# A change to a kernel

A Trainium2 kernel in raw Bass. Each change is traced through the code before it is run; then its result is given, and at the end why.

## The inputs

From the reference program:

~~~python
D_MODEL = 1024
BATCH = 1
SEQ = 512
DEPTH = 1
CTX_LEN = 256
GRID_W = 64
NORM_EPS = 1e-6
SGU_WIDTH = 1024
SGU_GROUPS = 8
SGU_GROUP_DIM = SGU_WIDTH // SGU_GROUPS
CHUNK = 128
TINY_DIM = 64
ATTN_BLOCK = 128
ROPE_BASE = 10000.0
NA_HEADS = 16
NA_HEAD_DIM = 32
NA_WIDTH = NA_HEADS * NA_HEAD_DIM
NA_ROWS = 8
NA_COLS = 16
N_EXPERTS = 64
TOP_K = 8
EXPERT_FF = 256
SHARED_FF = 256
ROUTE_SCALE = 2.5
EXPERT_BLOCK = 128
COL_U = 0
COL_V = COL_U + SGU_WIDTH
COL_TQ = COL_V + SGU_WIDTH
COL_TK = COL_TQ + TINY_DIM
COL_TV = COL_TK + TINY_DIM
COL_NQ = COL_TV + TINY_DIM
COL_NK = COL_NQ + NA_WIDTH
COL_NV = COL_NK + NA_WIDTH
COL_GA = COL_NV + NA_WIDTH
COL_GB = COL_GA + D_MODEL
IN_WIDTH = COL_GB + D_MODEL
N_META = 16
EPS = 1e-6
MLA_HEADS = 8
MLA_Q_LORA = 384
MLA_KV_LORA = 256
MLA_NOPE = 64
MLA_ROPE = 32
MLA_V = 64
MLA_QK = MLA_NOPE + MLA_ROPE
RET_HEADS = 8
RET_DK = 64
RET_DV = 128
PEER_HEADS = 8
PEER_NKEYS = 128
PEER_EXPERTS = PEER_NKEYS * PEER_NKEYS
PEER_DQ = 128
def setup_inputs(seed=0):
    out = dict(first_inputs(seed))
    for name, value in second_inputs(seed + 1).items():
        if name != "x":
            out[name + "_2"] = value
    return out
def setup_inputs(seed=0):
    import zlib
    import numpy as np
    out = dict(_drawn_inputs(seed))
    spreads = {}
    factors = {'b_in': 3.289,
     'sgu_ln_b': 3.394,
     'na_rpb': 4.235,
     'g_q_lora_2': 7.46,
     'g_kv_lora_2': 6.015,
     'g_qk_q_2': 7.764,
     'g_qk_k_2': 7.53,
     'g_ret_gn_2': 23.98,
     'g_ffn_2': 7.199}
    for name, (base, spread) in spreads.items():
        noise = np.random.default_rng([zlib.crc32(name.encode()), seed]).standard_normal(out[name].shape)
        drawn = base * np.exp(spread * noise) if base else spread * noise
        out[name] = __import__('jax').numpy.asarray(drawn.astype(out[name].dtype))
    for name, factor in factors.items():
        out[name] = (out[name] * factor).astype(out[name].dtype)
    return out
~~~

## The kernel

This version passes the check below. Parts that the changes do not touch are left out, as marked.

~~~python
from contextlib import ExitStack
import concourse.bass as bass
from concourse import mybir
ALU = mybir.AluOpType
ACT = mybir.ActivationFunctionType
F32 = mybir.dt.float32
F32R = mybir.dt.float32r
U32 = mybir.dt.uint32
AX = mybir.AxisListType.X
P = 128
S, D = 512, 1024
T = S // P
# ... lines 13 to 19 left out
MH, MNOPE, MROPE, MV = 8, 64, 32, 64
# ... lines 21 to 41 left out
        self.sem, self.base = sem, 0
    def at(self, n):
        return self.base + n
class Core:
# ... lines 46 to 53 left out
    def sb(self, name, shape, dt=F32, high=False):
# ... lines 55 to 63 left out
        if high:
            at, free_to = self.top - size, self.top
            for a, b in sorted(self.held, reverse=True):
# ... lines 67 to 85 left out
    def hold(self, t, part):
# ... lines 87 to 108 left out
def hold_clock(nc, bank, left, right, times=8):
    for _ in range(times):
        nc.tensor.matmul(bank, left, right, start=True, stop=True)
# ... lines 112 to 222 left out
def normalise(core, sources, width, out, begin=None):
# ... lines 224 to 260 left out
def turn(core, jobs, loads=(), begin=None):
# ... lines 262 to 316 left out
def norm_turned(core, sources, width, dst, spans, begin=None, first=None):
# ... lines 318 to 327 left out
    turn(core, jobs, begin=begin)
    core.drop(xn)
class Halves:
    def __init__(self, core, raw, name, hi=None, lo=None):
# ... lines 332 to 338 left out
        self.core, shape = core, [P, self.NW, size]
# ... lines 340 to 366 left out
def project(core, blocks, halve=(), side=None, ring=None, then=(), second_from=0):
# ... lines 368 to 381 left out
    units = [(b, u) for b, (_, us) in enumerate(blocks) for u in us]
    side = side or {}
    def beside(name, b):
# ... lines 385 to 392 left out
        before = [n for n, (ub, _) in enumerate(units) if ub == b][-1] + 1
# ... lines 394 to 398 left out
    with core.psum("ps_unit", [P, NP, W_BLOCK], F32) as ps, nc.Block() as block:
        @block.sync
        def _(sp):
            for b, src in enumerate([src for src, _ in blocks] + list(then[:NW])):
# ... lines 403 to 406 left out
                for piece in beside("sp", b):
                    piece(sp, lambda b: evicted(sp, b))
        @block.tensor
        def _(pe):
            for n, (b, (pairs, rows, cols, _, _)) in enumerate(units):
# ... lines 412 to 429 left out
                if n == len(units) - 1 or units[n + 1][0] != b:
                    for piece in beside("pe", b):
                        piece(pe, lambda b: evicted(pe, b))
        def write_out(eng, name, halve_block, halve_chunk):
# ... lines 434 to 438 left out
                if i == min(3, first_chunks):
                    halve_block(0, 1)
                if i == first_chunks and len(blocks) > 1:
                    halve_block(1, 0)
                    halve_block(1, 1)
                if i < len(chunks):
                    halve_chunk(i)
            for b in range(len(blocks)):
                if b and b + 1 < len(blocks):
                    halve_block(b + 1, 0)
                    halve_block(b + 1, 1)
                pieces = beside(name, b)
                for n, (ub, (_, rows, cols, e, evacuate)) in enumerate(units):
                    if ub == b and e == name:
                        eng.wait_ge(mm.sem, b_mm + n + 1)
                        evacuate(ps[0:rows, n % NP, 0:cols], link).then_inc(out[name].sem, 1)
                        if pieces:
                            pieces.pop(0)(eng, link, ready)
                for piece in pieces:
                    piece(eng, link, ready)
        @block.scalar
        def _(act):
            def high_chunk(i):
                x, k = chunks[i]
                nc.scalar.activation(x.hi[:, k, :], x.raw[:, k, :], ACT.Copy).then_inc(x_hi_done.sem, 1)
            def high(b, half):
                ring.wait_fetched(act, start + b, half)
                nc.scalar.activation(half_of(w_hi, b, half), half_of(w, b, half), ACT.Copy).then_inc(w_hi_done.sem, 1)
            write_out(act, "act", high, high_chunk)
        @block.vector
        def _(dve):
            def low_chunk(i):
                x, k = chunks[i]
                dve.wait_ge(x_hi_done.sem, b_xh + i + 1)
                nc.vector.tensor_tensor(x.lo[:, k, :], x.raw[:, k, :], x.hi[:, k, :].bitcast(F32), ALU.subtract) \
                    .then_inc(x_lo_done.sem, 1)
            def low(b, half):
                dve.wait_ge(w_hi_done.sem, b_wh + 2 * b + half + 1)
                nc.vector.tensor_tensor(half_of(w_lo, b, half), half_of(w, b, half),
                                        half_of(w_hi, b, half).bitcast(F32), ALU.subtract) \
                    .then_inc(w_lo_done.sem, 1)
            write_out(dve, "dve", low, low_chunk)
    ring.start += len(blocks)
    ring.ahead = len(then[:NW])
    mm.base += len(units)
    w_hi_done.base += 2 * len(blocks)
    w_lo_done.base += 2 * len(blocks)
    x_hi_done.base += len(chunks)
    x_lo_done.base += len(chunks)
    for e in out:
        out[e].base += outs_before(len(units), e)
    if own:
        ring.close()
def features_unit(x, k_chunks, m, n, engine, evacuate):
    def pairs(w_hi, w_lo):
        both = []
        for k in range(k_chunks):
            hi, lo = w_hi[:, k, m * P:(m + 1) * P], w_lo[:, k, m * P:(m + 1) * P]
            both += [(hi, x.hi[:, k, n]), (hi, x.lo[:, k, n]), (lo, x.hi[:, k, n])]
        return both
    return pairs, P, n.stop - n.start, engine, evacuate
def tokens_unit(x, k_chunks, tok, cols, engine, evacuate, c0=0):
    def pairs(w_hi, w_lo):
        both = []
        for k in range(k_chunks):
            hi, lo = w_hi[:, k, c0:c0 + cols], w_lo[:, k, c0:c0 + cols]
            both += [(x.hi[:, k, tok], hi), (x.hi[:, k, tok], lo), (x.lo[:, k, tok], hi)]
        return both
    return pairs, tok.stop - tok.start, cols, engine, evacuate
def joined(core, x):
    nc = core.nc
    with nc.Block() as block:
        @block.vector
        def _(dve):
            nc.vector.tensor_tensor(x.raw[:], x.hi[:].bitcast(F32), x.lo[:].bitcast(F32), ALU.add)
    core.drop(x.hi)
def rope(nc, link, x1, x2, cos, sin, o1, o2, tmp):
    nc.vector.tensor_tensor(tmp[0], x1, cos, ALU.mult)
    nc.vector.tensor_tensor(tmp[1], x2, sin, ALU.mult)
    nc.vector.tensor_tensor(tmp[2], x2, cos, ALU.mult)
# ... lines 519 to 525 stand in the diff
    GROUPS, R = U // G, G * dv
    FAR_TILES = max(len(u[7]) for u in units)
    WIDE = max(u[2] + u[4] for u in units)
    B, V = (3 if G > 1 else 2), 2 * G
    s, pr = core.sb("scores", [P, B, WIDE]), core.sb("probs", [P, B, WIDE])
    prT = core.sb("probsT", [P, V, S + FAR_TILES * P])
    low = core.sb("minima", [P, B])
    ones, inv = core.sb("ones", [P, dv]), core.sb("inv_sums", [R, P])
    zero = core.sb("zero", [P, 1])
    scored, low_done, exped, turned = (core.sig(n) for n in ("scored", "maxed", "exped", "probs_turned"))
    near_by, far_by = ([core.sig(f"{n}_out_dve"), core.sig(f"{n}_out_act")] for n in ("near", "far"))
    valued, group_out, ones_done = core.sig("valued"), core.sig("group_out"), core.sig("ones_done")
    chain = core.sig("dve_chain")
    sigs = (scored, low_done, exped, turned, valued, group_out, ones_done)
    bs, bl, be, bt, bv, bo, b1 = (x.base for x in sigs)
    b_near, b_far = [x.base for x in near_by], [x.base for x in far_by]
    ident = core.ident
    with (core.psum("ps_s", [P, 2, 2 * S], F32) as ps_s, core.psum("ps_ptn", [P, 2, S], F32) as ps_ptn,
          core.psum("ps_ptf", [P, S], F32) as ps_ptf, core.psum("ps_o", [P, S], F32) as ps_o, nc.Block() as block):
        def wait_near(eng, n):
            eng.wait_ge(near_by[n % 2].sem, b_near[n % 2] + n // 2 + 1)
        def wait_far(eng, n):
            eng.wait_ge(far_by[1 - n % 2].sem, b_far[1 - n % 2] + n // 2 + 1)
        def wait_slot(eng, n):
            eng.wait_ge(turned.sem, bt + n + 1)
            if n >= V:
                eng.wait_ge(valued.sem, bv + n // G - 1)
        @block.gpsimd
        def _(pool):
            if beside:
                beside(pool)
        @block.tensor
        def _(pe):
            def score(n):
                q, kn, near, kf, far, _, _, _ = units[n]
                if n >= 2:
                    pe.wait_ge(low_done.sem, bl + n - 1)
                nc.tensor.matmul(ps_s[:, n % 2, S - near:S], q, kn, start=True, stop=True)
                nc.tensor.matmul(ps_s[:, n % 2, S:S + far], q, kf, start=True, stop=True).then_inc(scored.sem, 1)
            def turn_probs(n):
                _, _, near, _, _, _, _, vf = units[n]
                pe.wait_ge(exped.sem, be + n + 1)
                if n >= 2:
                    wait_near(pe, n - 2)
                if n >= 1:
                    wait_far(pe, n - 1)
                for i in range(near // P):
                    nc.tensor.transpose(ps_ptn[:, n % 2, i * P:(i + 1) * P], pr[:, n % B, i * P:(i + 1) * P], ident[:])
                for i, v in enumerate(vf):
                    rows = v.shape[0]
                    last = nc.tensor.transpose(ps_ptf[0:rows, i * P:(i + 1) * P],
                                               pr[:, n % B, near + i * P:near + i * P + rows], ident[:])
                last.then_inc(turned.sem, 1)
            def value(g):
                first = g * G
                for n in range(first, first + G):
                    wait_near(pe, n)
                    wait_far(pe, n)
                if g >= 1:
                    pe.wait_ge(group_out.sem, bo + g)
                total = len(units[first][6]) + len(units[first][7])
                for lo in (0, P):
                    for i in range(total):
                        for n in range(first, first + G):
                            v = (units[n][6] + units[n][7])[i]
                            rows, i0 = v.shape[0], n % G * dv
                            last = nc.tensor.matmul(ps_o[i0:i0 + dv, lo:lo + P], v if lo == 0 else ones[0:rows, :],
# ... lines 593 to 603 stand in the diff
            value(GROUPS - 1)
        def near_copy(n):
            near = units[n][2]
            return prT[:, n % V, 0:near], ps_ptn[:, n % 2, 0:near]
        def far_copy(n):
            near, vf = units[n][2], units[n][7]
            rows, wide = vf[0].shape[0], len(vf) * P
            return prT[0:rows, n % V, near:near + wide], ps_ptf[0:rows, 0:wide]
        @block.vector
        def _(dve):
            link = linked(dve, chain)
            def minimum(n):
                _, _, near, _, far, bias, _, _ = units[n]
                if bias is None:
                    bias = zero[:].to_broadcast([P, near + far])
                dve.wait_ge(scored.sem, bs + n + 1)
                if n >= B:
                    dve.wait_ge(exped.sem, be + n - B + 1)
                nc.vector.tensor_tensor_reduce(s[:, n % B, 0:near + far], ps_s[:, n % 2, S - near:S + far], bias, 1.0,
                                               -NEG, ALU.add, ALU.min, low[:, n % B:n % B + 1]).then_inc(low_done.sem, 1)
            def out(g):
                dve.wait_ge(valued.sem, bv + g + 1)
                link(nc.vector.reciprocal(inv[:], ps_o[0:R, P:2 * P]))
                nc.vector.tensor_tensor(outs[g], ps_o[0:R, 0:P], inv[:], ALU.mult).then_inc(group_out.sem, 1)
            nc.vector.memset(ones[:], 1.0).then_inc(ones_done.sem, 1)
            link(nc.vector.memset(zero[:], 0.0))
            minimum(0)
            made = 0
            for n in range(U):
                if n + 1 < U:
                    minimum(n + 1)
                if n > G and (n - 1) % G == 0:
                    out(made)
                    made += 1
                wait_slot(dve, n)
                dst, src = near_copy(n) if n % 2 == 0 else far_copy(n)
                nc.vector.tensor_copy(dst, src).then_inc((near_by if n % 2 == 0 else far_by)[0].sem, 1)
            for g in range(made, GROUPS):
                out(g)
        @block.scalar
        def _(act):
            def exponential(n):
                _, _, near, _, far, _, _, _ = units[n]
                act.wait_ge(low_done.sem, bl + n + 1)
                if n >= B:
                    act.wait_ge(turned.sem, bt + n - B + 1)
                nc.scalar.activation(pr[:, n % B, 0:near + far], s[:, n % B, 0:near + far], ACT.Exp,
                                     bias=low[:, n % B:n % B + 1], scale=-1.0).then_inc(exped.sem, 1)
            exponential(0)
            for n in range(U):
                if n + 1 < U:
                    exponential(n + 1)
                wait_slot(act, n)
                dst, src = near_copy(n) if n % 2 else far_copy(n)
                nc.scalar.activation(dst, src, ACT.Copy).then_inc((near_by if n % 2 else far_by)[1].sem, 1)
    for x, count in zip(sigs, (U, U, U, U, GROUPS, GROUPS, 1)):
        x.base += count
    for x in near_by + far_by:
        x.base += U // 2
    core.drop(s, pr, prT, low, ones, inv, zero)
def near_attention(core, nq, nk, nv, near_bias, onT, begin):
    nc = core.nc
    NV = len(V_AT)
    U, H = T * NAH, NAH
    AT = (0, 64, 192, 256)
    TURNS = ((0, 64), (0, 128), (0, 128), (64, 128))
    V_OF = ((0, 1), (1, 2), (2, 3), (3, 4))
    V_ROWS = ((slice(0, 64), slice(0, P)), (slice(0, P), slice(0, P)), (slice(0, P), slice(0, P)),
              (slice(0, P), slice(64, P)))
    F = CTX // P
    WIDE = NEAR + CTX
    s = core.sb("scores", [P, 4, WIDE])
    pr, prT = core.sb("probs", [P, 3, WIDE]), core.sb("probsT", [P, 3, WIDE])
    low = core.sb("minima", [P, 4])
    sums, inv = core.sb("sums", [P, U]), core.sb("inv_sums", [P, U])
    rows = core.sb("near_rows", [P, 2, NAH * NAD])
    scored, low_done, exped, turned = (core.sig(n) for n in ("scored", "maxed", "exped", "probs_turned"))
    copied_dve, copied_act, valued = core.sig("near_out"), core.sig("far_out"), core.sig("valued")
    normed, rows_turned, tile_out = core.sig("inv_done"), core.sig("inv_turned"), core.sig("group_out")
    chain = core.sig("dve_chain")
    bs, bl, be, bt, bd, ba, bv, bn, br, bo = (x.base for x in (
        scored, low_done, exped, turned, copied_dve, copied_act, valued, normed, rows_turned, tile_out))
# ... lines 686 to 691 left out
    with (core.psum("ps_s", [P, 4, WIDE], F32) as ps_s, core.psum("ps_pt", [P, 2, WIDE], F32) as ps_pt,
          core.psum("ps_o", [P, 2, NAH * NAD], F32) as ps_o, nc.Block() as block):
# ... lines 694 to 702 left out
        def _(pe):
# ... lines 704 to 713 left out
            def turn_probs(n):
                j = n // H
                pe.wait_ge(exped.sem, be + n + 1)
# ... lines 717 to 721 left out
            def value(n):
# ... lines 723 to 726 left out
                tiles = list(zip(V_OF[j], V_ROWS[j])) + [(NV + i, slice(0, P)) for i in range(F)]
                for i, (v, r) in enumerate(tiles):
                    last = nc.tensor.matmul(ps_o[:, j % 2, h * NAD:(h + 1) * NAD], prT[r, n % 3, i * P:(i + 1) * P],
                                            nv[r, v, h * NAD:(h + 1) * NAD], start=i == 0, stop=i == len(tiles) - 1)
                last.then_inc(valued.sem, 1)
            def turn_rows(j):
                pe.wait_ge(normed.sem, bn + j + 1)
                for c in range(4):
                    last = nc.tensor.transpose(ps_o[:, j % 2, c * P:(c + 1) * P], rows[:, j % 2, c * P:(c + 1) * P],
# ... lines 736 to 738 left out
            hold_clock(nc, ps_pt[:, 1, :], nq[:, 0, 0:P], nk[:, 0, 0:WIDE])
# ... lines 740 to 748 left out
            hold_clock(nc, ps_pt[:, 1, :], nq[:, 0, 0:P], nk[:, 0, 0:WIDE], 4)
            turn_rows(T - 1)
        @block.vector
        def _(dve):
            link = linked(dve, chain)
            def minimum(n):
                j, h = divmod(n, H)
                dve.wait_ge(scored.sem, bs + n // 4 + 1)
                if n >= 4:
                    dve.wait_ge(exped.sem, be + n - 3)
# ... lines 759 to 761 left out
            def normalise_rows(j):
# ... lines 763 to 766 left out
                nc.vector.tensor_tensor(rows[:, j % 2].rearrange("p (h d) -> p h d", h=H),
                                        ps_o[:, j % 2].rearrange("p (h d) -> p h d", h=H),
                                        inv[:, j * H:(j + 1) * H].unsqueeze(2).to_broadcast([P, H, NAD]), ALU.mult) \
                    .then_inc(normed.sem, 1)
            def rows_out(j):
                dve.wait_ge(rows_turned.sem, br + j + 1)
                dst = onT[:].rearrange("p k (r c) -> p k c r", r=ROWS)[:, :, j * P // ROWS:(j + 1) * P // ROWS, :]
                nc.vector.tensor_copy(dst, ps_o[:, j % 2].rearrange("p (k c r) -> p k c r", k=4, r=ROWS)) \
# ... lines 775 to 792 left out
        def _(act):
            def exponential(n):
# ... lines 795 to 797 left out
                nc.scalar.activation(pr[:, n % 3], s[:, n % 4], ACT.Exp, bias=low[:, n % 4:n % 4 + 1], scale=-1.0,
                                     accum_out=sums[:, n:n + 1]).then_inc(exped.sem, 1)
# ... lines 800 to 808 left out
    for x, count in ((scored, U // 4), (low_done, U), (exped, U), (turned, U), (copied_dve, U // 2), (copied_act, U // 2),
# ... lines 810 to 812 left out
def first_mixer(core, a, keep, scratch):
# ... lines 814 to 839 left out
    NV = len(V_AT)
# ... lines 841 to 863 left out
    def toks(t):
# ... lines 865 to 881 left out
    for b in range(4):
        columns(1024, b, [tokens_unit(h, KD, toks(t), 256, "dve", plus_row(v[:, t, b * 256:(b + 1) * 256], b * 256, 256))
                          for t in range(T)])
    blocks.append((dram_rows(a["w_in"], 2048, 2240),
                   [tokens_unit(h, KD, toks(t), 192, "dve", plus_row(tiny[:, t, :], D, 192)) for t in range(TC)]))
# ... lines 887 to 1038 left out
    attend(core, [[(tqT[:, toks(j)], tkT[:, 0:S], S, tkT[:, S:S + CTX], CTX, None, vt[:T], vt[T:])]
                  for j in range(T)], TINY, [otT[:, toks(j)] for j in range(T)], make_bias)
# ... lines 1041 to 1065 left out
    with core.psum("ps_sgu", [P, 2, S], F32) as ps, nc.Block() as block:
# ... lines 1067 to 1074 left out
        def _(pe):
            hold_clock(nc, ps[:, 1, :], u[:, 0, 0:P], u[:, 0, :])
# ... lines 1077 to 1134 left out
    project(core, [(src, [tokens_unit(merged, KD, toks(t), 512, "dve", residual(t, slice(b * 512, (b + 1) * 512)))
# ... lines 1136 to 1138 left out
def load(core, pairs, stored=None):
# ... lines 1140 to 1160 left out
NV = NR - E
# ... lines 1162 to 1200 left out
def experts(core, a, keep, scratch):
# ... lines 1202 to 1209 left out
    units = [(0, 0), (0, 1), (0, 2), (1, 0), (1, 1)]
# ... lines 1211 to 1888 left out
    core.hold(w_hi, xn)
# ... lines 1890 to 1900 left out
def second_mixer(core, a, keep):
# ... lines 1902 to 1904 left out
    L = S + META
    rows = [P] * T + [META]
    toks = [slice(t * P, (t + 1) * P) for t in range(T)] + [slice(S, L)]
# ... lines 1908 to 1932 left out
    def token_block(w, at, n, dst, d0, n_tiles, engine="dve", k_chunks=KD, src=None):
        src = hidden if src is None else src
        return (dram_rows(w, at, at + n),
                [tokens_unit(src, k_chunks, toks[t], n, engine, plain(dst[0:rows[t], t, d0:d0 + n], engine))
# ... lines 1937 to 1992 left out
    silu_blocks = [(dram_rows(w, g0 + b * 512, g0 + (b + 1) * 512),
                    [tokens_unit(hidden, KD, toks[t], 512, "act",
# ... lines 1995 to 2039 left out
    with (core.psum("ps_rs", [P, 2, 4, P], F32) as ps_s, core.psum("ps_kv", [P, 4, P], F32) as ps_kv,
          core.psum("ps_ry", [P, 2, 512], F32) as ps_y, nc.Block() as block):
        @block.tensor
        def _(pe):
            pe.wait_ge(decayed.sem, 1)
            for n in range(T):
# ... lines 2046 to 2054 left out
                for h in range(RH):
                    c, p0 = h // 2, h % 2 * RDK
                    last = nc.tensor.matmul(ps_s[:, h % 2, c, :], rkT[p0:p0 + RDK, c, toks[n]],
                                            rqT[p0:p0 + RDK, c, toks[n]], start=True, stop=True)
# ... lines 2059 to 2063 left out
                for h in range(RH):
# ... lines 2065 to 2067 left out
                    last = nc.tensor.matmul(ps_y[:, h // 4, hv], qx[:, c, toks[n]], state[:, c, h % 2, :],
# ... lines 2069 to 2139 left out
    q, kv = core.sb("mla_q", [P, T, MH, MQK]), core.sb("mla_kv", [P, TM, MH, P])
# ... lines 2141 to 2151 left out
    kk = core.sb("mla_k", [P, TM, MH, MQK])
    g_rows = core.sb("g_qk", [P, 2, MQK])
    tab = core.sb("mla_rope", [P, 2, TM, MROPE // 2])
    sq = core.sb("mla_sq", [P, MH, MQK])
    tmp = core.sb("rope_tmp", [P, 4, MH, 16])
    rot = core.sb("rot", [P, MH, MROPE])
    st = core.sb("mla_stat", [P, 3, 2 * TM, MH])
    causal = core.sb("causal", [P, S + META])
    yT = core.sb("ret_yT", [P, KD, S])
    turn(core, [([(ry[:, t, c * P:(c + 1) * P], t * P) for t in range(T)], copied(nc, yT[:, c, :], P, S))
                for c in range(KD)],
         [(g_rows[:], a["g_qk"].partition_broadcast(P)), (tab[:], a["k_rope_mla"]), (causal[:], a["k_causal"])])
    core.drop(ry)
    items = [(q, t, 0, t) for t in range(T)] + [(kk, t, 1, TM + t) for t in range(TM)]
    b_var2, b_root3 = var.base, root.base
    def mla_begin(dve, link, ready):
        link(nc.vector.memset(st[:], 1.0))
        link(nc.vector.tensor_scalar(g_rows[:, 0, :], g_rows[:, 0, :], MQK ** -0.5, None, ALU.mult))
        for t in range(TM):
            r = slice(0, rows[t])
            nc.vector.tensor_copy(kk[r, t, :, 0:MNOPE], kv[r, t, :, 0:MNOPE])
            ins = nc.vector.tensor_copy(kk[r, t, :, MNOPE:MQK],
                                        ckv[r, t, KVL:].unsqueeze(1).to_broadcast([rows[t], MH, MROPE]))
        link(ins)
    def mla_squares(part):
        def piece(dve, link, ready):
            for src, t, _, i in part:
                r = slice(0, rows[t])
                link(nc.vector.tensor_tensor(sq[r], src[r, t], src[r, t], ALU.mult))
                link(nc.vector.tensor_reduce(st[r, 0, i, :], sq[r], AX, ALU.add))
            if part[-1] is items[-1]:
                nc.vector.tensor_scalar(st[:, 1], st[:, 0], 1.0 / MQK, EPS, ALU.mult, ALU.add).then_inc(var.sem, 1)
        return piece
    def mla_root(act, link, ready):
        act.wait_ge(var.sem, b_var2 + 1)
        nc.scalar.activation(st[:, 2], st[:, 1], ACT.Sqrt).then_inc(root.sem, 1)
    def mla_rope(item):
        src, t, which, i = item
        def piece(dve, link, ready):
            if item is items[0]:
                dve.wait_ge(root.sem, b_root3 + 1)
                link(nc.vector.reciprocal(st[:, 1], st[:, 2]))
            r, n = slice(0, rows[t]), rows[t]
            link(nc.vector.tensor_tensor(src[r, t], src[r, t], st[r, 1, i, :].unsqueeze(2).to_broadcast([n, MH, MQK]),
                                         ALU.mult))
            link(nc.vector.tensor_tensor(src[r, t], src[r, t],
                                         g_rows[r, which, :].unsqueeze(1).to_broadcast([n, MH, MQK]), ALU.mult))
            cos, sin = (tab[r, j, t, :].unsqueeze(1).to_broadcast([n, MH, 16]) for j in range(2))
            rope(nc, link, src[r, t, :, MNOPE:MNOPE + 16], src[r, t, :, MNOPE + 16:MQK], cos, sin,
                 rot[r, :, 0:16], rot[r, :, 16:32], [tmp[r, i] for i in range(4)])
            link(nc.vector.tensor_copy(src[r, t, :, MNOPE:MQK], rot[r]))
        return piece
    za, zr = core.sb("gate_za", [P, KD, S]), core.sb("gate_zr", [P, KD, S])
    blocks = []
    for dst, c0 in ((za, z0), (zr, z0 + D)):
        for b in range(4):
            blocks.append((dram_rows(w, c0 + b * 256, c0 + (b + 1) * 256),
                           [features_unit(hidden, KD, m, all_tok, "act",
                                          lambda ps, link, d=dst[:, 2 * b + m, :]: nc.scalar.activation(d, ps, ACT.Sigmoid))
                            for m in range(2)]))
    project(core, blocks, (),
            {"act": {2: [mla_root]},
             "dve": {0: [mla_begin, mla_squares(items[:4])], 1: [mla_squares(items[4:])],
                     2: [mla_rope(i) for i in items[:2]], 3: [mla_rope(i) for i in items[2:4]],
                     4: [mla_rope(i) for i in items[4:6]], 5: [mla_rope(i) for i in items[6:8]],
                     6: [mla_rope(i) for i in items[8:]]}}, ring,
            [dram_rows(a["w_mla_out"], b * 256, (b + 1) * 256) for b in range(2)])
    var.base += 1
    root.base += 1
    core.drop(g_rows, tab, sq, tmp, rot, st, ckv, hT, hidden.hi)
    qT, kT, kmT = core.sb("mla_qT", [MQK, MH, S]), core.sb("mla_kT", [MQK, MH, S]), core.sb("mla_kmT", [MQK, MH, META])
    jobs = []
    for h in range(MH):
        jobs.append(([(q[:, t, h, :], t * P) for t in range(T)], scaled(nc, qT[:, h, :], MQK, S, -1.0)))
        jobs.append(([(kk[:, t, h, :], t * P) for t in range(T)], copied(nc, kT[:, h, :], MQK, S)))
    jobs.append(([(kk[0:META, T, h, :], h * META) for h in range(MH)],
                 copied(nc, kmT[:].rearrange("p h m -> p (h m)"), MQK, MH * META)))
    turn(core, jobs)
    core.drop(q, kk)
    omT = core.sb("mla_outT", [P, 4, S])
    tiles = []
    for j in range(T):
# ... lines 2234 to 2240 stand in the diff
    core.drop(omT, yT, zr)
    merged = Halves(core, za, "merged_2")
    project(core, [(src,
                    [tokens_unit(merged, KD, toks[t], 256, "dve",
                                 lambda ps, link, d=x[:, t, b * 256:(b + 1) * 256]:
                                 nc.vector.tensor_tensor(d, d, ps, ALU.add)) for t in range(T)])
                   for b, src in enumerate(out_blocks)], [merged], ring=ring,
            then=[dram_rows(a["w_peer_q"], b * 256, (b + 1) * 256) for b in range(2)])
    core.drop(za, merged.hi)
    return ring
def merge(core, ga, gb, first, second, ring, then):
    nc = core.nc
    def gated(m):
        return lambda ps, link: nc.vector.tensor_tensor(ga[:, m, :], ps, ga[:, m, :], ALU.mult)
    def gated_sum(m):
        def evacuate(ps, link):
            link(nc.vector.tensor_tensor(gb[:, m, :], ps, gb[:, m, :], ALU.mult))
            return nc.vector.tensor_tensor(ga[:, m, :], ga[:, m, :], gb[:, m, :], ALU.add)
        return evacuate
    halved = isinstance(first[0], Halves)
    h1, h2 = (first[0], second[0]) if halved else (Halves(core, first[0], "x1"), Halves(core, second[0], "x2"))
    blocks = []
    for (src, k_chunks, w), evacuate in (((h1, *first[1:]), gated), ((h2, *second[1:]), gated_sum)):
        for b in range(4):
            blocks.append((dram_rows(w, b * 256, (b + 1) * 256),
                           [features_unit(src, k_chunks, m, slice(0, S), "dve", evacuate(2 * b + m))
                            for m in range(2)]))
    project(core, blocks, () if halved else [h1, h2], ring=ring, then=then, second_from=4)
    core.drop(h1.hi, h2.hi)
GE = 2
NG = PNK // GE
TD = T - 1
SD = TD * P
TC = 6
CT = SD // TC
GB = 4
FAST = 4
NPIECE = 6
GATES_FROM = PH * T + 4 - FAST
PER_STEP = 4
NBATCH = SD // GB
PER_CHUNK = CT // GB
NROW = 8
VQ, NA = 4, 4
FIRST_BACK = NG - 5
FIRST_ACTS = ((), (0,), (1,), (2,), (3,))
GATES_TO = GATES_FROM + NBATCH // PER_STEP
def ranked_at(t):
    return PH * (t + 1) - FAST
def pieces(step):
    for t in range(T):
        n = step - ranked_at(t) - 1
        if t < T - 1 and 0 <= n < NPIECE:
            return [(t, n)]
        if t == T - 1 and 0 <= n < 2:
            return [(t, i) for i in range(n * NPIECE // 2, (n + 1) * NPIECE // 2)]
    return []
def rows_at(step):
    if step <= ranked_at(0) + NPIECE or (step < GATES_FROM and pieces(step)):
        return 0
    if step < GATES_FROM:
        return 2
    return 3
def row_steps():
    at = []
    while not at or at[-1] < P:
        at.append(min(P, (at[-1] if at else 0) + rows_at(len(at))))
    at.append(P)
    n, end = len(at), 2 * NG - 4
    return at + [P + min(P, -(-P * (step + 1 - n) // (end - n))) for step in range(n, 2 * NG)]
ROW_STEPS = row_steps()
def rows_by(step):
    return ROW_STEPS[step] if step >= 0 else 0
def rows_in(step):
    return range(rows_by(step - 1), rows_by(step))
N_WIDE, N_SHORT = 4, 4
NC = N_WIDE * PK + (PK - N_WIDE) * N_SHORT
assert all(i < N_WIDE or j < N_SHORT for i in range(PK) for j in range(PK) if (i + 1) * (j + 1) <= PK)
def peer(core, a, keep, scratch, out, ring):
    nc = core.nc
# ... lines 2321 to 2399 left out
    shifted, exped = core.sig("gate_shifted"), core.sig("gate_exped")
# ... lines 2401 to 2427 left out
    with core.psum("ps_peer", [P, 8, S], F32) as ps, nc.Block() as block:
# ... lines 2429 to 2508 left out
        def _(act):
# ... lines 2510 to 2552 left out
            for n in range(NG):
                for m in keys_for(n):
                    key_copy(m)
                for t in range(T):
                    if n == ranked_at(t) + 1:
                        act.wait_ge(shifted.sem, t + 1)
                        nc.scalar.activation(chosen[:, 2, t], chosen[:, 2, t], ACT.Exp).then_inc(exped.sem, 1)
# ... lines 2560 to 2580 left out
        def _(dve):
# ... lines 2582 to 2661 left out
            def divide(t):
                dve.wait_ge(exped.sem, t + 1)
# ... lines 2664 to 2828 left out
        core = Core(nc, stack)
# ... lines 2830 to 2834 left out
        core.ident = keep["ident"]
# ... lines 2836 to 2942 left out
~~~

## The check

Each version is built for the chip and then run in the instruction-level simulator with its race detector on. The run must end, and the outputs must be finite and agree with the reference within bounds. A version can fail by a data race, a semaphore race, a deadlock, NaN or inf, wrong values, a read of memory that it has not written, or a refusal by the build. The simulator fills memory that was never written with NaN and refuses most reads of bytes that still belong to an earlier tile. The race detector takes semaphore waits and drains, with what follows from them, as order. Queue order serves between TensorE's matmuls and transposes, except in the row-tile case below; on another engine it does not order a compute instruction's write after an earlier compute instruction's read, whatever the distance. It also counts as data races, when nothing orders them, two engines on one PSUM bank and 32-partition quadrant, reads included; two matmuls from different row tiles of one tiling mode into one bank and quadrant; and two Pool instructions in which different Q7 cores both read or both write the same 16 partitions, the cores being counted from each operand's start partition. A wait on an engine's compute instruction covers its earlier compute instructions. Most reads of SBUF or PSUM bytes last written under another tensor's name are refused, padding included.

## Change 1, to the kernel above

~~~diff
--- before.py
+++ after.py
@@ -519,7 +519,7 @@
     link(nc.vector.tensor_tensor(tmp[3], x1, sin, ALU.mult))
     nc.vector.tensor_tensor(o1, tmp[0], tmp[1], ALU.subtract)
     link(nc.vector.tensor_tensor(o2, tmp[2], tmp[3], ALU.add))
-def attend(core, tiles, dv, outs, beside=None):
+def attend(core, tiles, dv, outs, beside=None, hold=()):
     nc = core.nc
     units = [u for heads in tiles for u in heads]
     U, G = len(units), min(len(tiles[0]), P // dv)
@@ -593,11 +593,18 @@
                                                     prT[0:rows, n % V, i * P:(i + 1) * P], start=i == 0,
                                                     stop=i == total - 1)
                 last.then_inc(valued.sem, 1)
+            def hold_here(n, times):
+                q, kn = units[n][:2]
+                hold_clock(nc, ps_o[:, 2 * P:4 * P], q, kn[:, 0:2 * P], times)
             pe.wait_ge(ones_done.sem, b1 + 1)
             score(0)
             for n in range(U):
                 if n + 1 < U:
                     score(n + 1)
+                if n == 0 and hold:
+                    hold_here(hold[0], 8)
+                if n in hold:
+                    hold_here(hold[0], 1)
                 turn_probs(n)
                 if n % G == 0 and n >= G:
                     value(n // G - 1)
@@ -2234,7 +2241,8 @@
         near = (j + 1) * P
         tiles.append([(qT[:, h, toks[j]], kT[:, h, 0:near], near, kmT[:, h, :], META, causal[:, S - near:S + META],
                        [kv[:, t, h, MNOPE:P] for t in range(j + 1)], [kv[0:META, T, h, MNOPE:P]]) for h in range(MH)])
-    attend(core, tiles, MV, [omT[:, c, toks[j]] for j in range(T) for c in range(4)])
+    tiles.reverse()
+    attend(core, tiles, MV, [omT[:, c, toks[j]] for j in reversed(range(T)) for c in range(4)], hold=range(MH, T * MH))
     core.drop(qT, kT, kmT, kv, causal)
     out_blocks = [dram_rows(a["w_mix_out"], b * 256, (b + 1) * 256) for b in range(4)]
     merge(core, za, zr, (omT, 4, a["w_mla_out"]), (yT, KD, a["w_ret_out"]), ring, out_blocks)
~~~

### Trace

1. The diff, hunk by hunk.
 - `attend` gains `hold=()`.
 - `hold_here(n, times)` is new. It issues TensorE matmuls through `hold_clock` into `ps_o[:, 2 * P:4 * P]`, reading `units[n]`'s q and `kn[:, 0:2 * P]`. No semaphore is touched.
 - The PE loop calls it 8 times at n == 0 and once at each n in `hold`, between `score(n + 1)` and `turn_probs(n)`.
 - The MLA call reverses `tiles` and the j order of `outs`, and passes `hold=range(MH, T * MH)`, i.e. 8..31.

2. Sizes. For MLA, dv = 64, so G = min(8, 128 // 64) = 2, U = 32, GROUPS = 16, V = 4, B = 3. After the reversal, units 0..7 have j = 3 (near 512), 8..15 have j = 2 (384), 16..23 have j = 1 (256), and 24..31 have j = 0 (128). `hold[0]` is 8, so `hold_here` always reads unit 8: q is `qT[:, 0, toks[2]]`, [96, 128], and kn is `kT[:, 0, 0:384]`, cut to 256 columns. The output is [128, 256] fp32 inside one 2 KiB bank. The operands are the kind that `score` already multiplies, so they are legal and written.

3. Does the reversal mismatch outputs? Groups go j = 3 first, two heads each, so g = 0..3 matches `omT[:, c, toks[3]]` for c = 0..3. The comprehension over `reversed(range(T))` with c inside gives the same order. WIDE stays 512 + 16, from a max. Within group g both units share j, so `total` agrees. This closes.

4. Does the other `attend` call change? There `hold` is `()`, which is false at n == 0, and `n in hold` is false. Nothing is issued.

5. Do hold matmuls disturb accumulation? `start=True` clears the written bits of the whole bank on all four quadrants, as the Trainium skill's PSUM page states. But `value(g)` issues both its halves without a hold between, and its own first matmuls have `start=i == 0`. The columns are 256:512, while `out` reads 0:256. Sums and data survive, since only bits are cleared. Values stay right.

6. Is the bank free while a hold writes it? `ps_o` is [P, 512] fp32, exactly one bank, and DVE's `out(g)` reads `ps_o[0:R, P:2 * P]` and `ps_o[0:R, 0:P]` with R = 128. Disjoint columns give no protection: the PSUM page says that two engines collide per bank and quadrant, whichever bytes they touch. So an order between each `out` and each hold is needed.

7. The 8 holds at n = 0: no `value` or `out` has been issued, and every later `out` waits on `valued`, whose increments come from later PE matmuls. Ordered.

8. Take n = 8, the first trip of the single holds. On PE, `value(2)` ran at the end of n = 6. Then n = 7 gives score(8), turn_probs(7); n = 8 gives score(9), the hold, turn_probs(8), then `value(3)`, which holds the wait `group_out >= bo + 3`. On DVE, `out(2)` stands at n = 7, after minimum(8) and before the n = 7 copy.

9. Which PE waits before the hold cover `out(2)`?
 - score(9) waits `low_done >= bl + 8`, i.e. minimum(7), issued in DVE trip 6, before `out(2)`.
 - turn_probs(7) waits exped(7), near(5) and far(6). near(5) is `near_by[1]`, ScalarE; far(6) is `far_by[1]`, ScalarE. Those follow `turned` and `valued`, not `out(2)`.
 - value(2) waited for `group_out` 2, which is `out(1)`.
 - The DVE copy of trip 7, far(7) in `far_by[0]`, does follow `out(2)`, but turn_probs(8) waits on it after the hold.
 Nothing orders `out(2)` before the hold.

10. Could the hold precede `out(2)` instead? `out(2)` waits `valued >= bv + 3`, from `value(2)`, and follows minimum(8), which waits scored(8). Both are PE instructions issued before score(9) and the hold, so neither covers the hold. The pair is unordered both ways: a TensorE write against a VectorE read in one bank, all quadrants.

11. A middle trip and the last agree. At n = 9, `out(3)` follows minimum(10), after score(10), while the hold follows score(10) on PE: unordered again. At n = 31, `value(14)` ended trip 30 and `out(14)` comes in DVE trip 31; the hold waits through score(31) only for minimum(29). Unordered.

12. Deadlock: no wait or increment was added, so the counts of all semaphores are as before. Space in PSUM and SBUF does not grow.

13. Weighing: indices, values and counts close, and the riskiest access is the hold's write into `ps_o`'s bank. Its guard, `pe.wait_ge(group_out.sem, bo + g)`, sits later, in `value`. The forecast is a data race, a PSUM bank conflict between the hold matmul at n = 8 and `out(2)`.

Verdict before the run: it fails with a data race (chance of passing: 4 in 100).

### Result

The version failed with a data race.

~~~text
PsumBankConflict: PSUM bank conflict (core 0): DVE READ(ps_o_226) and the earlier PE WRITE(ps_o_226) both use PSUM bank 7, partitions 0-31, and nothing orders them: the earlier instruction is PE instruction #9503 and engine DVE is only synchronized with PE instructions through #9495.
Prior Instruction I-20831 :  PE Matmult out=[dt.float32@ps_o_226_set+256:[[512, 128], [1, 256]]] in=[dt.float32@mla_kT_212_20501_set:[[4096, 96], [1, 256]], dt.float32@mla_qT_211_20500_set+256:[[4096, 96], [1, 128]]] start_tensor_calc=True stop_tensor_calc=True tile_size=(128, 128) tile_position=(0, 0) 
Current Instruction I-21349 : DVE Reciprocal wait:S[valued]>=71 out=[dt.float32@inv_sums_221_20652_set:[[128, 128], [1, 128]]] in=[dt.float32@ps_o_226_set+128:[[512, 128], [1, 128]]]  update:S[dve_chain]++1
~~~

## Trying a fix

Steps 9 and 10 found it: PE #9503 is the hold's write at `ps_o` +256, the DVE Reciprocal is `out`'s read at +128, and DVE is synchronized only through #9495. A repair needs a bank whose reader is awaited; `ps_ptn[:, n % 2]`, behind near(n - 2), stalls less than `group_out`.

~~~diff
--- before.py
+++ after.py
@@ -595,6 +595,8 @@
                 last.then_inc(valued.sem, 1)
             def hold_here(n, times):
-                q, kn = units[n][:2]
-                hold_clock(nc, ps_o[:, 2 * P:4 * P], q, kn[:, 0:2 * P], times)
+                q, kn = units[hold[0]][:2]
+                if n >= 2:
+                    wait_near(pe, n - 2)
+                hold_clock(nc, ps_ptn[:, n % 2, 0:2 * P], q, kn[:, 0:2 * P], times)
             pe.wait_ge(ones_done.sem, b1 + 1)
             score(0)
@@ -603,7 +605,7 @@
                     score(n + 1)
                 if n == 0 and hold:
-                    hold_here(hold[0], 8)
+                    hold_here(n, 8)
                 if n in hold:
-                    hold_here(hold[0], 1)
+                    hold_here(n, 1)
                 turn_probs(n)
                 if n % G == 0 and n >= G:
~~~

The only earlier reader of the hold's new bank is near(n - 2), now awaited; near(n) waits for `turned`, which follows the hold on TensorE. The transposes then overwrite every column that `near_copy` reads. The wait repeats one in `turn_probs`, and near(n - 2) needs only earlier TensorE work, so no deadlock arises. Counts and PSUM space stay the same. A fault in the reversed order that the first message hid is the remaining, small risk. Chance of passing: 93 in 100.

The patched version passed the check.

The pass confirms that the hold conflicts with no reader in its new bank, and it bears the new order of units out; nothing was run on a chip. The patch cures the fault and keeps every hold.

"The only earlier reader" is false: near(n - 4) and before read that bank too, but `turn_probs(n - 2)` waited for near(n - 4). "Stalls less" was not timed. Nor does a repair need another bank: a wait on `group_out`, up to the `out` of the last `value` issued, before each hold in `ps_o` would order it too.

## Why change 1 failed

The deciding rule is on the Trainium skill's PSUM page: two engines on one bank and quadrant need an order, even at disjoint columns. If the accesses overlap in time, a chip raises `PSUM_COLLISION` and the read mostly returns wrong data.

Before the change only `value` wrote `ps_o`, behind `pe.wait_ge(group_out.sem, bo + g)`.

The trace in hindsight. The forecast was right, by the cause that the run bears out. Steps 6, 8, 9 and 10 decided it and hold on a recount: one bank, and neither engine's waits order `out(2)` against the hold. Step 1 is loosely worded: at n == 0 the loop calls `hold_here` once, and that call issues 8 matmuls.

The message does not name the trip, but its numbers fit the hold at n = 8: after the second matmul of `score(8)`, #9495, come the five transposes of `turn_probs(7)`, the two matmuls of `score(9)` and the hold, #9503. The later pairs in step 11 also recount as unordered, but the run stopped at the first message. Steps 3 and 12, on the reversal and on deadlock, are borne out by the patched version, which keeps the reversal and ran to the end, though with one repeated wait added.

To carry over. When matmuls are added, find the reads and writes by other engines in the PSUM bank and quadrants they write, and check that semaphores order each of these before or after each added matmul, even when the columns are disjoint.
